# Layer with modulated norms, gated attention, state-space mixer and convolutional FFN

A Trainium2 kernel in Tile, and a series of changes to it. Each change is traced through the code, then its result is given.

The kernel normalises 512 tokens of width 1024, modulates them with a vector projected from `c`, and feeds the result to a state-space mixer and a three-branch gated attention, then to a gated FFN with a three-tap convolution. Most large projections split each fp32 operand into a high and a low F32R part and issue three matmuls per product in `mm3`, accumulating in PSUM tags "acc", "tr" and "ms". The state-space part works on 64 chunks of 8 tokens: GpSimd carries the state `X` from chunk to chunk, and TensorE applies the matrices `W`, `M` and `VV` inside the chunks. SBUF is divided into the pools `pc` and `p2`, open throughout, and `p1`, which `ctx1.close()` releases before `p3` opens for the FFN. Tiles of one tag share slots, and dependencies tracked on the tiles order DMA, TensorE, ScalarE, VectorE and GpSimd.

## The inputs

The reference program's inputs, by name, type and shape:

~~~text
x: float32 [1, 512, 1024]
c: float32 [1, 1024]
norm1_g: float32 [1, 1024]
norm2_g: float32 [1, 1024]
normf_g: float32 [1024]
w_ada: float32 [1, 1024, 6144]
b_ada: float32 [1, 6144]
w_in: float32 [1, 1024, 1816]
pe_k: float32 [1, 32, 64]
pe_v: float32 [1, 32, 64]
w_ck1: float32 [1, 2048, 256]
w_ck2: float32 [1, 256, 64]
w_cv1: float32 [1, 2048, 256]
w_cv2: float32 [1, 256, 64]
lam_re: float32 [1, 32, 64]
lam_im: float32 [1, 32, 64]
log_step: float32 [1, 32]
b_re: float32 [1, 32, 64, 16]
b_im: float32 [1, 32, 64, 16]
c_re: float32 [1, 32, 16, 64]
c_im: float32 [1, 32, 16, 64]
d_skip: float32 [1, 32, 16]
w_glu: float32 [1, 512, 512]
b_glu: float32 [1, 512]
attn_norm_g: float32 [1, 512]
ssm_norm_g: float32 [1, 512]
w_o: float32 [1, 1024, 1024]
w_up: float32 [1, 1024, 5632]
conv_w: float32 [1, 3, 5632]
conv_b: float32 [1, 5632]
w_down: float32 [1, 2816, 1024]
~~~

## The kernel

This version passes the check below.

~~~python
import math
from contextlib import ExitStack
import concourse.bass as bass
import concourse.tile as tile
from concourse import mybir
from concourse._compat import with_exitstack
F32 = mybir.dt.float32
F32R = mybir.dt.float32r
AF = mybir.ActivationFunctionType
ALU = mybir.AluOpType
PSUM = bass.MemoryType.PSUM
D = 1024
S = 512
NT = 4
KO = 8
H = 8
G = 32
PS = 64
C = 16
T = 8
NCH = 64
F = 2816
NP = F // 128
EPS = 1e-6
BIG = 1.0e30
GELU = 0.7978845608028654
E_REST = (math.e - 2.7182817459106445) / math.e
@with_exitstack
def tile_layer(ctx: ExitStack, tc: tile.TileContext, i, out: bass.AP, tap=None):
    nc = tc.nc
    V, A, P, PE = nc.vector, nc.scalar, nc.gpsimd, nc.tensor
    if tap is None:
        tap = lambda name, ap: None
    def bc(ap, *dims):
        return bass.AP(tensor=ap.tensor, offset=ap.offset, ap=[list(ap.ap[0])] + [[s, n] for s, n in dims])
    pp = ctx.enter_context(tc.tile_pool(name="psum", bufs=1, space=PSUM))
    pc = ctx.enter_context(tc.tile_pool(name="const", bufs=1))
    p2 = ctx.enter_context(tc.tile_pool(name="mid", bufs=1))
    ctx1 = ExitStack()
    p1 = ctx1.enter_context(tc.tile_pool(name="mixers", bufs=1))
    def acc(name):
        return pp.tile([128, 512], F32, tag="acc", name=name, bufs=4)
    def trp(name):
        return pp.tile([128, 512], F32, tag="tr", name=name, bufs=2)
    def msc(name):
        return pp.tile([128, 512], F32, tag="ms", name=name, bufs=2)
    def raw(name):
        return pc.tile([128, 1024], F32, tag="raw", name=name, bufs=4)
    def unit(name):
        return pc.tile([128, 2, 1024], F32R, tag="unit", name=name, bufs=4)
    def pt(shape, dt, name):
        return p1.tile(shape, dt, tag="pt", name=name, bufs=4)
    def f(ap):
        return ap.bitcast(F32)
    def split(hi, lo, src, eng):
        A.activation(hi, src, AF.Copy)
        eng.tensor_tensor(out=lo, in0=src, in1=f(hi), op=ALU.subtract)
    def weights(name, loads, n, eng):
        r = raw("r" + name)
        for dst, src in loads(r):
            nc.sync.dma_start(dst, src)
        u = unit("u" + name)
        split(u[:, 0, :n], u[:, 1, :n], r[:, :n], eng)
        return u
    def mm3(ps, w, m, start, stop):
        PE.matmul(ps, w[0], m[0], start=start, stop=False)
        PE.matmul(ps, w[0], m[1], start=False, stop=False)
        PE.matmul(ps, w[1], m[0], start=False, stop=stop)
    ident = pc.tile([128, 128], F32, name="ident")
    nc.sync.dma_start(ident, i["ident"])
    xt = p2.tile([128, NT, D], F32, tag="wv", name="xt")
    x_v = i["x"].rearrange("(t p) d -> p t d", p=128)
    for t in range(NT):
        nc.sync.dma_start(xt[:, t], x_v[:, t])
    cT = pc.tile([128, KO], F32, name="cT")
    nc.sync.dma_start(cT, i["c"].rearrange("(p k) -> p k", k=KO))
    rows = pt([108, 128], F32, "rows")
    r0 = 0
    col = {}
    for nm, n in (("norm1_g", 8), ("norm2_g", 8), ("b_ada", 48), ("attn_norm_g", 4), ("ssm_norm_g", 4),
                  ("b_glu", 4), ("pe_k", 16), ("pe_v", 16)):
        nc.sync.dma_start(rows[r0:r0 + n], i[nm].rearrange("(k p) -> k p", p=128))
        col[nm] = r0
        r0 += n
    mh = pc.tile([128, 1], F32, name="mh")
    P.memset(mh, -0.5)
    ones = pc.tile([128, 128], F32, name="ones")
    P.memset(ones, 1.0)
    def rsqrt(dst, src, scale, eps, name):
        v = p2.tile([128, 1], F32, tag="rs", name="v" + name, bufs=4)
        V.tensor_scalar(v, src, scale, eps, op0=ALU.mult, op1=ALU.add)
        P.tensor_tensor(out=dst, in0=v, in1=mh, op=ALU.pow)
    def ssq(src, name, eng=None):
        junk = raw("j" + name)
        q = p2.tile([128, 1], F32, tag="sq", name="q" + name, bufs=4)
        A.activation(junk, src, AF.Square, accum_out=q)
        return q
    cs = pc.tile([128, KO], F32, name="cs")
    A.activation(cs, cT, AF.Tanh, scale=0.5)
    V.scalar_tensor_tensor(cs, cs, 1.0, cT, op0=ALU.add, op1=ALU.mult)
    V.tensor_scalar(cs, cs, 0.5, None, op0=ALU.mult)
    xT = p1.tile([128, KO, S], F32, tag="q", name="xT")
    rs1 = pc.tile([128, NT], F32, name="rs1")
    for t in range(NT):
        q = ssq(xt[:, t], f"x{t}")
        rsqrt(rs1[:, t:t + 1], q, 1.0 / D, EPS, f"x{t}")
        V.tensor_scalar(xt[:, t], xt[:, t], rs1[:, t:t + 1], None, op0=ALU.mult)
        for hf in range(2):
            ps = trp(f"xT{t}{hf}")
            for k in range(4):
                PE.transpose(ps[:, k * 128:(k + 1) * 128], xt[:, t, (hf * 4 + k) * 128:(hf * 4 + k + 1) * 128], ident)
            A.activation(xT[:, hf * 4:hf * 4 + 4, t * 128:(t + 1) * 128], ps.rearrange("p (k n) -> p k n", k=4), AF.Copy)
    vt = pc.tile([128, 108], F32, name="vt")
    ps = msc("vt")
    PE.transpose(ps[:, :108], rows, ident[:108, :108])
    V.tensor_copy(vt, ps[:, :108])
    def vcol(nm, n, o=0):
        return vt[:, col[nm] + o:col[nm] + o + n]
    bsc = pc.tile([128, 2, KO], F32, name="bsc")
    V.tensor_scalar(bsc[:, 0], vcol("b_ada", 8, 8), 1.0, None, op0=ALU.add)
    V.tensor_scalar(bsc[:, 1], vcol("b_ada", 8, 32), 1.0, None, op0=ALU.add)
    ada_v = i["w_ada"].rearrange("(p k) n -> p k n", k=KO)
    def ada_acc(n0, name):
        a = p2.tile([128, 256], F32, tag="ada", name="a" + name, bufs=2)
        for hf in range(2):
            r = raw(f"ada{name}{hf}")
            nc.sync.dma_start(r.rearrange("p (k n) -> p k n", k=4), ada_v[:, hf * 4:hf * 4 + 4, n0:n0 + 256])
            for k in range(4):
                w = r[:, k * 256:(k + 1) * 256]
                ck = cs[:, hf * 4 + k:hf * 4 + k + 1]
                if hf == 0 and k == 0:
                    V.tensor_scalar(a, w, ck, None, op0=ALU.mult)
                else:
                    V.scalar_tensor_tensor(a, w, ck, a, op0=ALU.mult, op1=ALU.add)
        return a
    mod1 = pc.tile([128, 2, KO], F32, name="mod1")
    mod2 = pc.tile([128, 2, KO], F32, name="mod2")
    def modulation(mod, jj, sc0, sh0, norm, bi, name):
        for kind, n0 in ((0, sc0), (1, sh0)):
            a = ada_acc(n0 + jj * 256, f"{name}{jj}{kind}")
            ps = msc(f"m{name}{jj}{kind}")
            for e in range(2):
                PE.matmul(ps[:, e:e + 1], a[:, e * 128:(e + 1) * 128], ones[:, :1], start=True, stop=True)
            js = slice(2 * jj, 2 * jj + 2)
            if kind == 0:
                V.tensor_tensor(out=mod[:, 0, js], in0=ps[:, 0:2], in1=bsc[:, bi, js], op=ALU.add)
                V.tensor_tensor(out=mod[:, 0, js], in0=mod[:, 0, js], in1=vcol(norm, 8)[:, js], op=ALU.mult)
            else:
                o = sh0 // 128
                V.tensor_tensor(out=mod[:, 1, js], in0=ps[:, 0:2], in1=vcol("b_ada", 2, o + 2 * jj), op=ALU.add)
    win_v = i["w_in"].rearrange("(k p) n -> p k n", p=128)
    def win_unit(pieces, n, kk, eng, name):
        def loads(r):
            rv = r[:, :2 * n].rearrange("p (k n) -> p k n", k=2)
            res = []
            o = 0
            for c0, w in pieces:
                res.append((rv[:, :, o:o + w], win_v[:, 2 * kk:2 * kk + 2, c0:c0 + w]))
                o += w
            return res
        return weights(f"in{name}{kk}", loads, 2 * n, eng)
    hh = p2.tile([128, KO, S], F32R, tag="h", name="hh", bufs=2)
    hl = p2.tile([128, KO, S], F32R, tag="h", name="hl", bufs=2)
    zs = [acc(f"zs{s}") for s in range(4)]
    for jj in range(4):
        modulation(mod1, jj, 1024, 0, "norm1_g", 0, "a")
        u = win_unit([(1304, 512)], 512, jj, V, "s")
        for e in range(2):
            j = 2 * jj + e
            tmp = pt([128, S], F32, f"h{j}")
            V.tensor_scalar(tmp, xT[:, j], mod1[:, 0, j:j + 1], mod1[:, 1, j:j + 1], op0=ALU.mult, op1=ALU.add)
            split(hh[:, j], hl[:, j], tmp, V)
            for sp in range(4):
                w = [bc(x[:, j, sp:sp + 1], (4, 128)) for x in (hh, hl)]
                m = [u[:, x, e * 512:(e + 1) * 512] for x in range(2)]
                mm3(zs[sp], w, m, j == 0, j == KO - 1)
    tap("hh", f(hh))
    tap("hl", f(hl))
    gp = p2.tile([32, 24, 64], F32, tag="x", name="gp")
    n_gp = [0]
    def g64():
        n_gp[0] += 1
        return gp[:, n_gp[0] - 1]
    ls = pc.tile([32, 1], F32, name="ls")
    nc.sync.dma_start(ls, i["log_step"].rearrange("(g o) -> g o", o=1))
    lr, li = g64(), g64()
    nc.sync.dma_start(lr, i["lam_re"])
    nc.sync.dma_start(li, i["lam_im"])
    raws = p2.tile([32, 2, 2, 1024], F32, tag="zu", name="raws")
    for x, (nb, nm) in enumerate((("b_re", "c_re"), ("b_im", "c_im"))):
        nc.sync.dma_start(raws[:, 0, x], i[nb])
        nc.sync.dma_start(raws[:, 1].rearrange("g x n -> g (x n)").rearrange("g (c x p) -> g c x p", x=2, p=PS)[:, :, x],
                          i[nm].rearrange("g (c p) -> g c p", p=PS))
    step = pc.tile([32, 1], F32, name="step")
    eb = pc.tile([32, 1], F32, name="eb")
    P.memset(eb, math.e)
    P.tensor_tensor(out=step, in0=eb, in1=ls, op=ALU.pow)
    V.tensor_scalar(ls, ls, E_REST, 1.0, op0=ALU.mult, op1=ALU.add)
    V.tensor_tensor(out=step, in0=step, in1=ls, op=ALU.mult)
    mag, ang, nn, r_, sn, hs, cs_ = (g64() for _ in range(7))
    V.tensor_scalar(mag, lr, step, None, op0=ALU.mult)
    A.activation(mag, mag, AF.Tanh, scale=0.5)
    V.tensor_scalar(nn, mag, -1.0, 1.0, op0=ALU.mult, op1=ALU.add)
    V.reciprocal(nn, nn)
    V.scalar_tensor_tensor(mag, mag, 1.0, nn, op0=ALU.add, op1=ALU.mult)
    V.tensor_scalar(ang, li, step, None, op0=ALU.mult)
    MAGIC = 12582912.0
    V.tensor_scalar(nn, ang, 1.0 / (2 * math.pi), MAGIC, op0=ALU.mult, op1=ALU.add)
    V.tensor_scalar(nn, nn, MAGIC, None, op0=ALU.subtract)
    c1 = 6.28125
    c2 = 0.0019350051879882812
    c3 = 2 * math.pi - c1 - c2
    V.scalar_tensor_tensor(r_, nn, -c1, ang, op0=ALU.mult, op1=ALU.add)
    V.scalar_tensor_tensor(r_, nn, -c2, r_, op0=ALU.mult, op1=ALU.add)
    V.scalar_tensor_tensor(r_, nn, -c3, r_, op0=ALU.mult, op1=ALU.add)
    V.tensor_scalar(r_, r_, 3.1415925, -3.1415925, op0=ALU.min, op1=ALU.max)
    A.activation(sn, r_, AF.Sin)
    A.activation(hs, r_, AF.Sin, scale=0.5)
    V.tensor_tensor(out=hs, in0=hs, in1=hs, op=ALU.mult)
    V.tensor_scalar(cs_, hs, -2.0, 1.0, op0=ALU.mult, op1=ALU.add)
    pw = pt([32, T, 2, PS], F32, "pw")
    def tt(o, a, b, op, eng=None):
        (eng or V).tensor_tensor(out=o, in0=a, in1=b, op=op)
    ar, ai = pw[:, 0, 0], pw[:, 0, 1]
    tt(ar, mag, cs_, ALU.mult)
    tt(ai, mag, sn, ALU.mult)
    den, t1, t2, nr = g64(), g64(), g64(), g64()
    tt(den, lr, lr, ALU.mult)
    tt(t1, li, li, ALU.mult)
    tt(den, den, t1, ALU.add)
    V.reciprocal(den, den)
    V.tensor_scalar(nr, ar, 1.0, None, op0=ALU.subtract)
    ff = pt([32, 2, PS], F32, "ff")
    tt(t1, nr, lr, ALU.mult)
    tt(t2, ai, li, ALU.mult)
    tt(t1, t1, t2, ALU.add)
    tt(ff[:, 0], t1, den, ALU.mult)
    t3, t4 = g64(), g64()
    tt(t3, ai, lr, ALU.mult)
    tt(t4, nr, li, ALU.mult)
    tt(t3, t3, t4, ALU.subtract)
    tt(ff[:, 1], t3, den, ALU.mult)
    tmpp = pt([32, 2, 4, PS], F32, "tmpp")
    n = 1
    while n < T:
        m = min(n, T - n)
        o_ = [pw[:, n:n + m, x] for x in range(2)]
        a_ = [pw[:, 0:m, x] for x in range(2)]
        b_ = [bc(pw[:, n - 1, x], (0, m), (1, 64)) for x in range(2)]
        x0, x1 = tmpp[:, 0, :m], tmpp[:, 1, :m]
        tt(x0, a_[0], b_[0], ALU.mult)
        tt(x1, a_[1], b_[1], ALU.mult)
        tt(o_[0], x0, x1, ALU.subtract)
        tt(x0, a_[0], b_[1], ALU.mult)
        tt(x1, a_[1], b_[0], ALU.mult)
        tt(o_[1], x0, x1, ALU.add)
        n += m
    RI = p2.tile([128, 9, 2, G], F32, name="RI")
    Ff = p2.tile([128, 2, G], F32, name="Ff")
    ps = trp("ri")
    for t in range(T):
        PE.transpose(ps[:, t * 32:(t + 1) * 32], pw[:, t].rearrange("g x p -> g (x p)"), ident[:32, :32])
    PE.transpose(ps[:, 256:288], ff.rearrange("g x p -> g (x p)"), ident[:32, :32])
    for x in range(2):
        for d in range(2):
            src = ps[x * 64:x * 64 + 64]
            A.activation(RI[d * 64:d * 64 + 64, 1:, x], src[:, 0:256].rearrange("p (t g) -> p t g", g=32), AF.Copy)
            A.activation(Ff[d * 64:d * 64 + 64, x], src[:, 256:288], AF.Copy)
    C1, C2, Bb1, Bb2 = (p2.tile([128, G, C], F32, tag="bc", name=nm, bufs=4) for nm in ("C1", "C2", "Bb1", "Bb2"))
    B12 = pt([128, 2, G, C], F32, "B12")
    B1, B2 = B12[:, 0], B12[:, 1]
    for kind, d1, d2, s1, s2 in ((0, B1, B2, (1, 1), (-1, 1)), (1, C1, C2, (1, -1), (-1, -1))):
        ps = trp(f"bt{kind}")
        for c in range(C):
            in_ = bc(raws[:, 0, 0, c:c + 1], (C, 128)) if kind == 0 else bc(raws[:, 1, 0, 0:1], (1, 2048))[:, c * 128:(c + 1) * 128]
            PE.transpose(ps[:, c * 32:(c + 1) * 32], in_, ident[:32, :32])
        pv = ps.rearrange("p (c g) -> p g c", c=C)
        for x in range(2):
            a_, b_ = slice(x * 64, x * 64 + 64), slice(64 - x * 64, 128 - x * 64)
            A.activation(d1[a_], pv[a_], AF.Copy, scale=float(s1[x]))
            A.activation(d2[a_], pv[b_], AF.Copy, scale=float(s2[x]))
    def gb(ap):
        return bc(ap, (1, G), (0, C))
    tb = pt([128, G, C], F32, "tb")
    V.tensor_tensor(out=Bb1, in0=B1, in1=gb(Ff[:, 0]), op=ALU.mult)
    V.tensor_tensor(out=tb, in0=B2, in1=gb(Ff[:, 1]), op=ALU.mult)
    V.tensor_tensor(out=Bb1, in0=Bb1, in1=tb, op=ALU.add)
    V.tensor_tensor(out=Bb2, in0=B2, in1=gb(Ff[:, 0]), op=ALU.mult)
    V.tensor_tensor(out=tb, in0=B1, in1=gb(Ff[:, 1]), op=ALU.mult)
    V.tensor_tensor(out=Bb2, in0=Bb2, in1=tb, op=ALU.subtract)
    tap("Bb1", Bb1)
    tap("C1", C1)
    tap("RI", RI[:, 1:])
    def powers(dst, X1, X2, g0, ng, tau0, nt, tmp, eng):
        for op0, X, x, o in ((0, X1, 0, dst), (1, X2, 1, tmp)):
            r = bc(RI[:, tau0, x, g0], (1, ng), (64, nt), (0, C))
            v = bc(X[:, g0, 0], (C, ng), (0, nt), (1, C))
            eng.tensor_tensor(out=o, in0=r, in1=v, op=ALU.mult)
        eng.tensor_tensor(out=dst, in0=dst, in1=tmp, op=ALU.add)
    W = p2.tile([128, G, 128], F32, tag="wv", name="W")
    for gq in range(8):
        wbt = pt([128, 2, 4, T, C], F32, f"wb{gq}")
        wb, wt = wbt[:, 0], wbt[:, 1]
        P.tensor_copy(wb[:, :, 0], Bb1[:, gq * 4:gq * 4 + 4])
        powers(wb[:, :, 1:], Bb1, Bb2, gq * 4, 4, 1, T - 1, wt[:, :, 1:], P)
        ps = trp(f"W{gq}")
        for g in range(4):
            PE.transpose(ps[:, g * 128:(g + 1) * 128], wb[:, g].rearrange("p t c -> p (t c)"), ident)
        A.activation(W[:, gq * 4:gq * 4 + 4], ps.rearrange("p (g n) -> p g n", g=4), AF.Copy)
    tap("W", W)
    zu = p2.tile([128, 2, 2048], F32, tag="zu", name="zu")
    Z2 = zu[:, 0].rearrange("p (g r c) -> p g r c", r=4, c=C)
    for sp in range(4):
        src = zs[sp].rearrange("p (g c) -> p g c", c=C)
        if sp % 2:
            V.tensor_copy(Z2[:, :, 3 - sp], src)
        else:
            A.activation(Z2[:, :, 3 - sp], src, AF.Copy)
    U = zu[:, 1].rearrange("p (g k) -> p g k", k=NCH)
    for q in range(4):
        ps = trp(f"U{q}")
        for e in range(4):
            g = q * 8 + e * 2
            PE.transpose(ps[:, e * 128:(e + 1) * 128], Z2[:, g:g + 2].rearrange("p g r c -> p (g r c)"), ident)
        pv = ps.rearrange("p (e k s) -> p e k s", e=4, s=2)
        for g2 in range(2):
            for sh in range(2):
                dst = U[(1 - sh) * 64:(2 - sh) * 64, q * 8:q * 8 + 8].rearrange("p (e g) k -> p e g k", g=2)[:, :, g2]
                src = pv[g2 * 64:g2 * 64 + 64, :, :, sh]
                if sh:
                    V.tensor_copy(dst, src)
                else:
                    A.activation(dst, src, AF.Copy)
    X = p2.tile([128, NCH, 2, 16], F32, tag="x", name="X")
    P.memset(X[:, 0], 0.0)
    for q in range(4):
        ps = msc(f"L{q}")
        for e in range(8):
            PE.matmul(ps[:, e * 64:(e + 1) * 64], W[:, q * 8 + e], U[:, q * 8 + e], start=True, stop=True)
        gh, g0 = divmod(q * 8, 16)
        pv = ps.rearrange("p (g k) -> p k g", k=NCH)
        for x in range(2):
            src = pv[x * 64:(x + 1) * 64, 0:NCH - 1]
            dst = X[gh * 64:(gh + 1) * 64, 1:, x, g0:g0 + 8]
            A.activation(dst, src, AF.Copy)
    A4 = p2.tile([128, 2, 2, 16], F32, name="A4")
    for gh in range(2):
        hs_ = slice(gh * 64, gh * 64 + 64)
        for ro, ri, x, sg in ((0, 0, 0, 1.0), (0, 1, 1, -1.0), (1, 0, 1, 1.0), (1, 1, 0, 1.0)):
            V.tensor_scalar(A4[hs_, ro, ri], RI[hs_, T, x, gh * 16:gh * 16 + 16], sg, None, op0=ALU.mult)
    se = P
    for k in range(2, NCH):
        pr = p2.tile([128, 2, 2, 16], F32, tag="pr", name=f"pr{k}", bufs=2)
        ad = p2.tile([128, 2, 16], F32, tag="prs", name=f"ad{k}", bufs=2)
        se.tensor_tensor(out=pr, in0=A4, in1=bc(X[:, k - 1, 0], (0, 2), (16, 2), (1, 16)), op=ALU.mult)
        se.tensor_tensor(out=ad, in0=pr[:, :, 0], in1=pr[:, :, 1], op=ALU.add)
        se.tensor_tensor(out=X[:, k], in0=X[:, k], in1=ad, op=ALU.add)
    tap("X", X)
    rope_c = pc.tile([128, NT, 32], F32, name="rope_c")
    rope_s = pc.tile([128, NT, 32], F32, name="rope_s")
    nc.sync.dma_start(rope_c, i["rope_c"])
    nc.sync.dma_start(rope_s, i["rope_s"])
    def zmm(ps, us, n, t):
        for k in range(KO):
            u = us[k // 2]
            o = (k % 2) * n
            tk = slice(t * 128, (t + 1) * 128)
            mm3(ps[:, :n], (hh[:, k, tk], hl[:, k, tk]), (u[:, 0, o:o + n], u[:, 1, o:o + n]), k == 0, k == KO - 1)
    def rope(ps, blocks, b0, t, dst):
        c_ = bc(rope_c[:, t], (0, blocks), (0, 2), (1, 32))
        s_ = bc(rope_s[:, t], (0, blocks), (1, 32))
        z = ps[:, b0 * 64:(b0 + blocks) * 64].rearrange("p (b h d) -> p b h d", h=2, d=32)
        ta = pt([128, 2, blocks, 2, 32], F32, "rope")
        V.tensor_tensor(out=ta[:, 0], in0=z, in1=c_, op=ALU.mult)
        V.scalar_tensor_tensor(ta[:, 1, :, 0], z[:, :, 1], -1.0, s_, op0=ALU.mult, op1=ALU.mult)
        V.tensor_tensor(out=ta[:, 1, :, 1], in0=z[:, :, 0], in1=s_, op=ALU.mult)
        i0 = bc(ta[:, 0], (64, blocks), (0, 2), (1, 64))
        i1 = bc(ta[:, 1], (64, blocks), (0, 2), (1, 64))
        P.tensor_tensor(out=dst, in0=i0, in1=i1, op=ALU.add)
    KS = p1.tile([128, 2, 2, 1056], F32R, tag="ks", name="KS")
    E = p1.tile([128, 2, 2, 256], F32, tag="e", name="E")
    us = [win_unit([(640, 256), (512, 128), (1024, 128)], 512, kk, P, "k") for kk in range(4)]
    for t in range(NT):
        ps = acc(f"zk{t}")
        zmm(ps, us, 512, t)
        ko = pt([128, 8, 2, 64], F32, f"ko{t}")
        rope(ps, 6, 2, t, ko[:, 2:8])
        A.activation(ko[:, 0:2], bc(ps[:, 0:1], (64, 2), (0, 2), (1, 64)), AF.Copy)
        px = trp(f"kx{t}")
        for n, b in enumerate((2, 3, 6, 7)):
            PE.transpose(px[:, n * 128:(n + 1) * 128], ko[:, b].rearrange("p a d -> p (a d)"), ident)
        src = px.rearrange("p (b g n) -> p b g n", b=2, g=2)
        o = 32 + t * 256
        hi, lo = (bc(KS[:, 0, x, o:o + 1], (128, 2), (2112, 2), (1, 128)) for x in range(2))
        split(hi, lo, src, V)
        py = trp(f"ky{t}")
        for n, b in enumerate((4, 5, 0, 1)):
            PE.transpose(py[:, n * 128:(n + 1) * 128], ko[:, b].rearrange("p a d -> p (a d)"), ident)
        pv = py.rearrange("p (a n e) -> p a n e", a=4, e=2)
        for e in range(2):
            hs_ = slice(e * 64, e * 64 + 64)
            A.activation(E[hs_, :, :, t * 64:(t + 1) * 64].rearrange("p a g n -> p (a g) n"), pv[hs_, :, :, e], AF.Copy)
    VT = p1.tile([128, NT, 2, 2, 128], F32R, tag="vt", name="VT")
    GT = pc.tile([128, NT, H, 3], F32, name="GT")
    us = [win_unit([(896, 128), (1152, 152)], 280, kk, P, "v") for kk in range(4)]
    for t in range(NT):
        ps = acc(f"zv{t}")
        zmm(ps, us, 280, t)
        src = ps[:, 0:256].rearrange("p (b g d) -> p b g d", b=2, g=2)
        split(VT[:, t, :, :, 0:64], VT[:, t, :, :, 64:128], src, V)
        gv = GT[:, t].rearrange("p h b -> p (h b)")
        A.activation(gv, ps[:, 256:280], AF.Tanh, scale=0.5)
        V.tensor_scalar(gv, gv, 0.5, 0.5, op0=ALU.mult, op1=ALU.add)
    tap("GT", GT)
    tap("VT", f(VT))
    us = [win_unit([(0, 512)], 512, kk, P, "q") for kk in range(4)]
    QS = p1.tile([128, H, S], F32R, tag="q", name="QS")
    for t in range(NT):
        ps = acc(f"zq{t}")
        zmm(ps, us, 512, t)
        qo = pt([128, 8, 2, 64], F32, f"qo{t}")
        rope(ps, 8, 0, t, qo)
        for hf in range(2):
            px = trp(f"q{t}{hf}")
            for n in range(4):
                PE.transpose(px[:, n * 128:(n + 1) * 128], qo[:, hf * 4 + n].rearrange("p a d -> p (a d)"), ident)
            pv = px.rearrange("p (h n) -> p h n", h=4)
            dst = QS[:, hf * 4:hf * 4 + 4, t * 128:(t + 1) * 128]
            A.activation(dst, pv, AF.Copy)
            V.tensor_tensor(out=dst[64:128], in0=pv[64:128], in1=f(dst)[64:128], op=ALU.subtract)
    tap("QS", f(QS))
    VC = p1.tile([32, 2, 128], F32R, tag="vc", name="VC")
    V.memset(f(VC), 0.0)
    V.memset(f(KS)[:, :, :, 0:32], 0.0)
    w2k = raw("w2k")[:, :256].rearrange("p (k x n) -> p k x n", k=2, x=2)
    w2v = raw("w2v")[:, :128].rearrange("p (k n) -> p k n", k=2)
    for x in range(2):
        nc.sync.dma_start(w2k[:, :, x], i["w_ck2"].rearrange("(k p) n -> p k n", p=128))
    nc.sync.dma_start(w2v, i["w_cv2"].rearrange("(k p) n -> p k n", p=128))
    for kind, w1, pe in ((0, "w_ck1", "pe_k"), (1, "w_cv1", "pe_v")):
        AM = pt([128, 16, 2, 31], F32, f"am{kind}")
        ev = bc(E[:, kind, 0, 0:1], (1, 16), (256, 2), (8, 31))
        pv = bc(vcol(pe, 16), (1, 16), (0, 2), (0, 31))
        V.tensor_tensor(out=AM, in0=ev, in1=pv, op=ALU.add)
        wv_ = i[w1].rearrange("(m p) n -> p m n", p=128)
        ph = msc(f"hid{kind}")
        for q in range(4):
            r = raw(f"{w1}{q}")
            rv = r.rearrange("p (m n) -> p m n", m=4)
            nc.sync.dma_start(rv, wv_[:, q * 4:q * 4 + 4])
            for m in range(4):
                mm = q * 4 + m
                PE.matmul(ph[:62, :256], AM[:, mm].rearrange("p g n -> p (g n)"), rv[:, m], start=mm == 0, stop=mm == 15)
        hid = pt([62, 4, 256], F32, f"hd{kind}")
        gelu2(nc, hid[:, 0], ph[:62, :256], hid[:, 1], hid[:, 2], V)
        px = trp(f"ht{kind}")
        hT = pt([128, 2, 62], F32, f"hT{kind}")
        for k in range(2):
            PE.transpose(px[:, k * 62:(k + 1) * 62], hid[:, 0, k * 128:(k + 1) * 128], ident[:62, :62])
        V.tensor_copy(hT, px[:, :124].rearrange("p (k n) -> p k n", k=2))
        po = msc(f"co{kind}")
        if kind == 0:
            for k in range(2):
                PE.matmul(po[:, :62], w2k[:, k].rearrange("p x n -> p (x n)"), hT[:, k], start=k == 0, stop=k == 1)
            src = po[:, :62].rearrange("p (g n) -> p g n", g=2)
            A.activation(KS[:, :, 0, 0:31], src, AF.Copy, scale=0.5)
            V.scalar_tensor_tensor(KS[:, :, 1, 0:31], src, 0.5, f(KS)[:, :, 0, 0:31], op0=ALU.mult, op1=ALU.subtract)
        else:
            for g in range(2):
                for k in range(2):
                    PE.matmul(po[:31, g * 64:(g + 1) * 64], hT[:, k, g * 31:(g + 1) * 31], w2v[:, k], start=k == 0, stop=k == 1)
            src = po[:31, :128].rearrange("p (g n) -> p g n", g=2)
            A.activation(VC[:31, :, 0:64], src, AF.Copy, scale=0.5)
            V.scalar_tensor_tensor(VC[:31, :, 64:128], src, 0.5, f(VC)[:31, :, 0:64], op0=ALU.mult, op1=ALU.subtract)
    tap("KS", f(KS))
    tap("VC", f(VC))
    M = p2.tile([128, G, T, C], F32, tag="h", name="M", bufs=2)
    P.memset(M, 0.0)
    VV = p2.tile([128, G, T, C], F32, tag="wv", name="VV")
    for gq in range(8):
        gs = slice(gq * 4, gq * 4 + 4)
        wt = pt([128, 4, T, C], F32, f"vw{gq}")
        powers(VV[:, gs], C1, C2, gq * 4, 4, 1, T, wt, V if gq % 2 else P)
    dT = p1.tile([16, G], F32, tag="dT", name="dT")
    Dr = p1.tile([32, 16], F32, tag="Dr", name="Dr")
    nc.sync.dma_start(Dr, i["d_skip"])
    ps = trp("dT")
    PE.transpose(ps[:16, :32], Dr, ident[:32, :32])
    V.tensor_copy(dT, ps[:16, :32])
    for gq in range(8):
        gs = slice(gq * 4, gq * 4 + 4)
        ps = msc(f"K{gq}")
        for g in range(4):
            g_ = gq * 4 + g
            PE.matmul(ps[:16, g * 128:g * 128 + C], Bb1[:, g_], C1[:, g_], start=True, stop=True)
            PE.matmul(ps[:16, g * 128 + C:(g + 1) * 128], Bb1[:, g_], VV[:, g_, 0:T - 1].rearrange("p t c -> p (t c)"),
                      start=True, stop=True)
        kt = pt([16, 4, T, C], F32, f"kt{gq}")
        A.activation(kt.rearrange("p g t c -> p (g t c)"), ps[:16], AF.Copy)
        dg = p1.tile([16, 4, C], F32, tag="dg", name=f"dg{gq}", bufs=2)
        V.tensor_tensor(out=dg, in0=bc(dT[:, gs], (1, 4), (0, C)), in1=bc(ident[:16, 0:16], (0, 4), (1, C)), op=ALU.mult)
        V.tensor_tensor(out=kt[:, :, 0], in0=kt[:, :, 0], in1=dg, op=ALU.add)
        for r in range(T):
            nc.sync.dma_start(M[r * C:(r + 1) * C, gs, T - 1 - r:], kt[:, :, 0:r + 1])
    tap("M", M)
    XV = zu[:, 0].rearrange("p (g k) -> p g k", k=NCH)
    for gh in range(2):
        for x in range(2):
            A.activation(XV[x * 64:(x + 1) * 64, gh * 16:gh * 16 + 16],
                         X[gh * 64:(gh + 1) * 64, :, x].rearrange("p k g -> p g k"), AF.Copy)
    Y2 = p2.tile([128, T, 16, C], F32, tag="x", name="Y2")
    for gq in range(8):
        ps = msc(f"y{gq}")
        for e in range(4):
            g = gq * 4 + e
            o = ps[:64, e * 128:(e + 1) * 128]
            PE.matmul(o, U[:, g], M[:, g].rearrange("p t c -> p (t c)"), start=True, stop=False)
            PE.matmul(o, XV[:, g], VV[:, g].rearrange("p t c -> p (t c)"), start=False, stop=True)
        gh, g0 = divmod(gq * 4, 16)
        dst = Y2[gh * 64:(gh + 1) * 64, :, g0:g0 + 4]
        A.activation(dst, ps[:64].rearrange("p (g t c) -> p t g c", g=4, t=T), AF.Copy)
    ys = p2.tile([128, 2, NT, S], F32, tag="zu", name="ys")
    yy, sqs = ys[:, 0], ys[:, 1]
    for ct in range(4):
        gh, hf = divmod(ct, 2)
        hs_ = slice(gh * 64, gh * 64 + 64)
        ps = trp(f"yT{ct}")
        for t in range(T):
            PE.transpose(ps[:, t * 64:(t + 1) * 64], Y2[hs_, t, hf * 8:hf * 8 + 8].rearrange("p g c -> p (g c)"), ident[hs_, hs_])
        A.activation(yy[:, ct].rearrange("p (k t) -> p t k", t=T), ps.rearrange("p (t k) -> p t k", t=T), AF.Copy)
    tap("y", yy)
    yh = p2.tile([128, 2, NT, S], F32R, tag="wv", name="yh")
    for ct in range(4):
        ga = pt([128, 2, S], F32, f"ga{ct}")
        gelu2(nc, yy[:, ct], yy[:, ct], ga[:, 0], ga[:, 1], V)
        split(yh[:, 0, ct], yh[:, 1, ct], yy[:, ct], V)
    wg_v = i["w_glu"].rearrange("(k p) n -> p k n", p=128)
    us = [weights(f"glu{kk}", lambda r, kk=kk: [(r.rearrange("p (k n) -> p k n", k=2), wg_v[:, 2 * kk:2 * kk + 2])], 1024, P)
          for kk in range(2)]
    mixs = p2.tile([128, 2, NT, S], F32R, tag="h", name="mixs", bufs=2)
    hb = pc.tile([128, 12], F32, name="hb")
    V.tensor_scalar(hb[:, 0:4], vcol("b_glu", 4), 0.5, None, op0=ALU.mult)
    V.tensor_scalar(hb[:, 4:8], vcol("ssm_norm_g", 4), 0.25, None, op0=ALU.mult)
    sq_ps = msc("ssq_s")
    for n in range(4):
        ps = acc(f"glu{n}")
        for k in range(4):
            w = [us[k // 2][:, x, (k % 2) * 512 + n * 128:(k % 2) * 512 + (n + 1) * 128] for x in range(2)]
            mm3(ps, w, [yh[:, x, k] for x in range(2)], k == 0, k == 3)
        ga = pt([128, 2, S], F32, f"gb{n}")
        A.activation(ga[:, 0], ps, AF.Tanh, bias=hb[:, n:n + 1], scale=0.25)
        V.scalar_tensor_tensor(yy[:, n], ga[:, 0], 1.0, yy[:, n], op0=ALU.add, op1=ALU.mult)
        A.activation(mixs[:, 0, n], yy[:, n], AF.Copy, scale=hb[:, 4 + n:5 + n])
        V.scalar_tensor_tensor(mixs[:, 1, n], yy[:, n], hb[:, 4 + n:5 + n], f(mixs)[:, 0, n], op0=ALU.mult, op1=ALU.subtract)
    tap("y2", yy)
    A.activation(sqs, yy, AF.Square)
    r_s = pc.tile([128, NT], F32, name="r_s")
    for t in range(NT):
        for ct in range(4):
            PE.matmul(sq_ps[:, t:t + 1], sqs[:, ct, t * 128:(t + 1) * 128], ones[:, :1], start=ct == 0, stop=ct == 3)
        rsqrt(r_s[:, t:t + 1], sq_ps[:, t:t + 1], 1.0 / (16 * 512), EPS, f"s{t}")
    def gate_row(n0, name, pool, tag):
        g_ = pool.tile([128, D], F32, tag=tag, name=name)
        br = raw("b" + name)[:1]
        nc.sync.dma_start(br, i["b_ada"].rearrange("(o n) -> o n", o=1)[:, n0:n0 + D])
        for hf in range(2):
            ps = msc(f"{name}{hf}")
            for q in range(2):
                a = ada_acc(n0 + hf * 512 + q * 256, f"{name}{hf}{q}")
                o = ps[:, q * 256:(q + 1) * 256]
                PE.matmul(o, ones, a, start=True, stop=False)
                PE.matmul(o, ones[:1], br[:, hf * 512 + q * 256:hf * 512 + (q + 1) * 256], start=False, stop=True)
            A.activation(g_[:, hf * 512:(hf + 1) * 512], ps, AF.Copy)
        return g_
    gt1 = gate_row(2048, "gt1", p2, "x")
    tap("gt1", gt1)
    xr = p2.tile([128, NT, D], F32, tag="wv", name="xr")
    for t in range(NT):
        nc.sync.dma_start(xr[:, t], x_v[:, t])
    wo_v = i["w_o"].rearrange("(k p) n -> p k n", p=128)
    def residual(us, lhs, t, r, half):
        for nh in range(2):
            ps = acc(f"o{half}{t}{nh}")
            for k in range(4):
                mm3(ps, [lhs(x, k) for x in range(2)], [us[k][:, x, nh * 512:(nh + 1) * 512] for x in range(2)], k == 0, k == 3)
            n_ = slice(nh * 512, (nh + 1) * 512)
            tm = pt([128, 512], F32, f"ot{half}{t}{nh}")
            V.scalar_tensor_tensor(tm, ps, r, gt1[:, n_], op0=ALU.mult, op1=ALU.mult)
            P.tensor_tensor(out=xr[:, t, n_], in0=xr[:, t, n_], in1=tm, op=ALU.add)
    us = [weights(f"os{k}", lambda r, k=k: [(r, wo_v[:, 4 + k])], 1024, P) for k in range(4)]
    for t in range(NT):
        residual(us, lambda x, k: mixs[:, x, k, t * 128:(t + 1) * 128], t, r_s[:, t:t + 1], "s")
    for jj in range(4):
        modulation(mod2, jj, 4096, 3072, "norm2_g", 1, "b")
    dmask = pc.tile([128, 512], F32, name="dmask")
    cmask = pc.tile([128, NT, 32], F32, name="cmask")
    nc.sync.dma_start(dmask, i["dmask"])
    nc.sync.dma_start(cmask, i["cmask"])
    hg = hb[:, 8:12]
    V.tensor_copy(hg, vcol("attn_norm_g", 4))
    r_a = pc.tile([128, NT], F32, name="r_a")
    rs2 = pc.tile([128, NT], F32, name="rs2")
    Ss = p2.tile([128, 2, 2, 2, 512], F32, tag="h", name="Ss", bufs=2)
    us_a = [weights(f"oa{k}", lambda r, k=k: [(r, wo_v[:, k])], 1024, P) for k in range(4)]
    h2 = [None, None]
    for qt in range(NT):
        nk = 128 * (qt + 1)
        qs = slice(qt * 128, (qt + 1) * 128)
        oT = p1.tile([128, 4, 128], F32, tag="oT", name=f"oT{qt}", bufs=2)
        for g in range(2):
            mx = p1.tile([128, 4, 3], F32, tag="mx", name=f"mx{qt}{g}", bufs=2)
            sm = p1.tile([128, 4, 3], F32, tag="sm", name=f"sm{qt}{g}", bufs=2)
            sc = p1.tile([128, 4, 32], F32, tag="sc", name=f"sc{qt}{g}", bufs=2)
            for h4 in range(4):
                h = 4 * g + h4
                Sv = Ss[:, h4 // 2, h4 % 2]
                mp = p1.tile([128, 2, 2], F32, tag="mp", name=f"mp{qt}{h}", bufs=4)
                banks = [(0, 32, 1)] + ([(1, 288, min(2, qt))] if qt else []) + ([(2, 800, 1)] if qt == 3 else [])
                for b, k0, nch in banks:
                    n = nch * 256 + (32 if b == 0 else 0)
                    c0 = 0 if b == 0 else k0
                    ps = acc(f"sc{qt}{h}{b}")
                    for x in range(2):
                        PE.matmul(ps[:, :n], QS[:, h, qs], KS[:, g, x, c0:c0 + n], start=x == 0, stop=x == 1)
                    ch0 = (0, 1, 3)[b]
                    last = b == banks[-1][0]
                    mo = 384 - 128 * qt + 128 * ch0
                    if b == 0:
                        V.tensor_tensor_reduce(out=sc[:, h4], in0=ps[:, 0:32], in1=cmask[:, qt], scale=1.0, scalar=-0.5 * BIG,
                                               op0=ALU.add, op1=ALU.max, accum_out=mx[:, h4, 0:1])
                    for br in range(2):
                        base = (32 if b == 0 else 0) + br * 128
                        src = bc(ps[:, base:base + 1], (256, nch), (1, 128))
                        dst = Sv[:, br, ch0 * 128:(ch0 + nch) * 128].rearrange("p (c n) -> p c n", n=128)
                        msk = dmask[:, mo:mo + nch * 128].rearrange("p (c n) -> p c n", n=128)
                        init = -3.0e38 if b == 0 else mp[:, br, (b - 1) % 2:(b - 1) % 2 + 1]
                        ao = mx[:, h4, 1 + br:2 + br] if last else mp[:, br, b % 2:b % 2 + 1]
                        V.tensor_tensor_reduce(out=dst, in0=src, in1=msk, scale=1.0, scalar=init,
                                               op0=ALU.add, op1=ALU.max, accum_out=ao)
                V.tensor_scalar(mx[:, h4], mx[:, h4], -0.125, None, op0=ALU.mult)
                A.activation(sc[:, h4], sc[:, h4], AF.Exp, bias=mx[:, h4, 0:1], scale=0.125, accum_out=sm[:, h4, 0:1])
                for br in range(2):
                    A.activation(Sv[:, br, :nk], Sv[:, br, :nk], AF.Exp, bias=mx[:, h4, 1 + br:2 + br], scale=0.125,
                                 accum_out=sm[:, h4, 1 + br:2 + br])
            V.tensor_scalar(sm, sm, 1e-30, None, op0=ALU.max)
            V.reciprocal(sm, sm)
            V.tensor_tensor(out=sm, in0=sm, in1=GT[:, qt, 4 * g:4 * g + 4], op=ALU.mult)
            V.tensor_tensor(out=sc, in0=sc, in1=bc(sm[:, 0, 0:1], (3, 4), (0, 32)), op=ALU.mult)
            for h4 in range(4):
                for br in range(2):
                    ap = Ss[:, h4 // 2, h4 % 2, br, :nk]
                    s_ = sm[:, h4, 1 + br:2 + br]
                    if br == 0:
                        V.tensor_scalar(ap, ap, s_, None, op0=ALU.mult)
                    else:
                        A.activation(ap, ap, AF.Copy, scale=s_)
            po = msc(f"pv{qt}{g}")
            pc_ = trp(f"pc{qt}{g}")
            for h4 in range(4):
                PE.transpose(pc_[:32, h4 * 128:(h4 + 1) * 128], sc[:, h4], ident)
            pT = pt([32, 2, 512], F32R, f"pT{qt}{g}")
            split(pT[:, 0], pT[:, 1], pc_[:32], V)
            for x in range(2):
                PE.matmul(po, VC[:, g], pT[:, x], start=x == 0, stop=False)
            for kc in range(qt + 1):
                for br in range(2):
                    pc_ = trp(f"p{qt}{g}{kc}{br}")
                    for h4 in range(4):
                        PE.transpose(pc_[:, h4 * 128:(h4 + 1) * 128], Ss[:, h4 // 2, h4 % 2, br, kc * 128:(kc + 1) * 128], ident)
                    pT = pt([128, 2, 512], F32R, f"pt{qt}{g}{kc}{br}")
                    split(pT[:, 0], pT[:, 1], pc_, V)
                    for x in range(2):
                        PE.matmul(po, VT[:, kc, br, g], pT[:, x], start=False, stop=kc == qt and br == 1 and x == 1)
            tl = pt([64, 512], F32, f"tl{qt}{g}")
            A.activation(tl, po[64:128], AF.Copy)
            for e in range(2):
                dst = oT[e * 64:(e + 1) * 64, 2 * g:2 * g + 2]
                i0 = po[0:64].rearrange("p (c e n) -> p c e n", e=2, n=128)[:, :, e]
                i1 = tl.rearrange("p (c e n) -> p c e n", e=2, n=128)[:, :, e]
                V.tensor_tensor(out=dst, in0=i0, in1=i1, op=ALU.add)
        tap(f"oT{qt}", oT)
        sqa = pt([128, 4, 128], F32, f"sqa{qt}")
        A.activation(sqa, oT, AF.Square)
        pq = msc(f"ssqa{qt}")
        for ct in range(4):
            PE.matmul(pq[:, 0:1], sqa[:, ct], ones[:, :1], start=ct == 0, stop=ct == 3)
        rsqrt(r_a[:, qt:qt + 1], pq[:, 0:1], 1.0 / 512, EPS, f"a{qt}")
        mixa = p1.tile([128, 2, 4, 128], F32R, tag="e", name=f"mixa{qt}")
        for ct in range(4):
            A.activation(mixa[:, 0, ct], oT[:, ct], AF.Copy, scale=hg[:, ct:ct + 1])
            V.scalar_tensor_tensor(mixa[:, 1, ct], oT[:, ct], hg[:, ct:ct + 1], f(mixa)[:, 0, ct], op0=ALU.mult, op1=ALU.subtract)
        residual(us_a, lambda x, k: mixa[:, x, k], qt, r_a[:, qt:qt + 1], "a")
        if qt == 0:
            h2 = [p2.tile([128, KO, S], F32R, tag="h", name="h2h", bufs=2), p2.tile([128, KO, S], F32R, tag="zu", name="h2l")]
        q = ssq(xr[:, qt], f"y{qt}")
        rsqrt(rs2[:, qt:qt + 1], q, 1.0 / D, EPS, f"y{qt}")
        xn = pt([128, D], F32, f"xn{qt}")
        V.tensor_scalar(xn, xr[:, qt], rs2[:, qt:qt + 1], None, op0=ALU.mult)
        hx = pt([128, KO, 128], F32, f"hx{qt}")
        for hf in range(2):
            ps = trp(f"h2{qt}{hf}")
            for k in range(4):
                kk = hf * 4 + k
                PE.transpose(ps[:, k * 128:(k + 1) * 128], xn[:, kk * 128:(kk + 1) * 128], ident)
                if k % 2:
                    V.tensor_scalar(hx[:, kk], ps[:, k * 128:(k + 1) * 128], mod2[:, 0, kk:kk + 1], mod2[:, 1, kk:kk + 1],
                                    op0=ALU.mult, op1=ALU.add)
                else:
                    A.activation(hx[:, kk], ps[:, k * 128:(k + 1) * 128], AF.Identity, bias=mod2[:, 1, kk:kk + 1],
                                 scale=mod2[:, 0, kk:kk + 1])
        split(h2[0][:, :, qs], h2[1][:, :, qs], hx, V)
    tap("x1", xr)
    tap("h2", f(h2[0]))
    ctx1.close()
    p3 = ctx.enter_context(tc.tile_pool(name="ffn", bufs=1))
    crow = p3.tile([88, 2, 128], F32, name="crow")
    cv = p3.tile([128, 4, 2 * NP], F32, name="cv")
    nc.sync.dma_start(crow[:, 0], i["conv_w"].rearrange("(k p) -> k p", p=128)[0:88])
    nc.sync.dma_start(crow[0:44, 1], i["conv_w"].rearrange("(k p) -> k p", p=128)[88:132])
    nc.sync.dma_start(crow[44:88, 1], i["conv_b"].rearrange("(k p) -> k p", p=128))
    ps = trp("cv")
    for x in range(2):
        PE.transpose(ps[:, x * 88:(x + 1) * 88], crow[:, x], ident[:88, :88])
    V.tensor_copy(cv.rearrange("p a b -> p (a b)"), ps[:, :176])
    up_v = i["w_up"].rearrange("(k p) n -> p k n", p=128)
    gs = []
    for j in range(NP):
        us = []
        for kk in range(2):
            def loads(r, kk=kk):
                rv = r.rearrange("p (k s n) -> p k s n", k=4, s=2)
                return [(rv[:, :, s], up_v[:, 4 * kk:4 * kk + 4, s * F + j * 128:s * F + (j + 1) * 128]) for s in range(2)]
            us.append(weights(f"up{j}{kk}", loads, 1024, V))
        cvt = []
        for s in range(2):
            ps = acc(f"up{j}{s}")
            for k in range(KO):
                o = (k % 4) * 256 + s * 128
                mm3(ps, [us[k // 4][:, x, o:o + 128] for x in range(2)], [h2[x][:, k] for x in range(2)], k == 0, k == KO - 1)
            c_ = s * NP + j
            u_ = p3.tile([128, S], F32, tag=f"u{s}", name=f"u{j}{s}", bufs=2)
            A.activation(u_, ps, AF.Identity, bias=cv[:, 3, c_:c_ + 1], scale=cv[:, 2, c_:c_ + 1])
            V.scalar_tensor_tensor(u_[:, 1:], ps[:, :S - 1], cv[:, 1, c_:c_ + 1], u_[:, 1:], op0=ALU.mult, op1=ALU.add)
            V.scalar_tensor_tensor(u_[:, 2:], ps[:, :S - 2], cv[:, 0, c_:c_ + 1], u_[:, 2:], op0=ALU.mult, op1=ALU.add)
            cvt.append(u_)
        g_ = p3.tile([128, S], F32, tag="g", name=f"g{j}", bufs=NP)
        A.activation(cvt[0], cvt[0], AF.Silu)
        V.tensor_tensor(out=g_, in0=cvt[0], in1=cvt[1], op=ALU.mult)
        gs.append(g_)
    gt2 = gate_row(5120, "gt2", p2, "x")
    nf = p2.tile([128, D], F32, tag="zu", name="nf")
    nc.sync.dma_start(nf, bass.AP(tensor=i["normf_g"].tensor, offset=i["normf_g"].offset, ap=[[0, 128], [1, D]]))
    dn_v = i["w_down"].rearrange("(k p) n -> p k n", p=128)
    pd = [[None, None] for _ in range(NT)]
    mk = [acc, acc, acc, acc, trp, trp, msc, msc]
    TAIL = 3
    ghs = p2.tile([128, 4, 2, S], F32R, tag="h", name="ghs", bufs=2)
    tail = []
    def down(u, gh, t, j):
        for nh in range(2):
            if pd[t][nh] is None:
                pd[t][nh] = mk[2 * t + nh](f"dn{t}{nh}")
            mm3(pd[t][nh], [gh[:, x, t * 128:(t + 1) * 128] for x in range(2)],
                [u[:, x, nh * 512:(nh + 1) * 512] for x in range(2)], j == 0, j == NP - 1)
    for j in range(NP):
        u = weights(f"dn{j}", lambda r: [(r, dn_v[:, j])], 1024, V)
        gh = ghs[:, j % 4]
        split(gh[:, 0], gh[:, 1], gs[j], V)
        if j < NP - TAIL:
            for t in range(NT):
                down(u, gh, t, j)
        else:
            tail.append((u, gh, j))
    rs3 = pc.tile([128, NT], F32, name="rs3")
    for t in range(NT):
        for u, gh, j in tail:
            down(u, gh, t, j)
        for nh in range(2):
            n_ = slice(nh * 512, (nh + 1) * 512)
            tm = p3.tile([128, 512], F32, tag="fin", name=f"fin{t}{nh}", bufs=2)
            V.tensor_tensor(out=tm, in0=pd[t][nh], in1=gt2[:, n_], op=ALU.mult)
            V.tensor_tensor(out=xr[:, t, n_], in0=xr[:, t, n_], in1=tm, op=ALU.add)
        q = ssq(xr[:, t], f"z{t}")
        rsqrt(rs3[:, t:t + 1], q, 1.0 / D, EPS, f"z{t}")
        V.scalar_tensor_tensor(xr[:, t], xr[:, t], rs3[:, t:t + 1], nf, op0=ALU.mult, op1=ALU.mult)
        nc.sync.dma_start(out.rearrange("(t p) d -> p t d", p=128)[:, t], xr[:, t])
def gelu2(nc, dst, src, t0, t1, eng):
    nc.scalar.activation(t0, src, AF.Square)
    eng.tensor_scalar(t0, t0, 0.044715, 1.0, op0=ALU.mult, op1=ALU.add)
    eng.tensor_tensor(out=t0, in0=src, in1=t0, op=ALU.mult)
    nc.scalar.activation(t1, t0, AF.Tanh, scale=GELU)
    eng.scalar_tensor_tensor(dst, t1, 1.0, src, op0=ALU.add, op1=ALU.mult)
_FLAT = ("norm1_g", "norm2_g", "normf_g", "b_ada", "pe_k", "pe_v", "attn_norm_g", "ssm_norm_g", "b_glu", "conv_w",
         "conv_b", "c", "log_step")
_SHAPES = {"x": (S, D), "w_ada": (D, 6 * D), "w_in": (D, 1816), "w_ck1": (2048, 256), "w_ck2": (256, 64),
           "w_cv1": (2048, 256), "w_cv2": (256, 64), "lam_re": (G, PS), "lam_im": (G, PS), "b_re": (G, PS * C),
           "b_im": (G, PS * C), "c_re": (G, C * PS), "c_im": (G, C * PS), "d_skip": (G, C), "w_glu": (512, 512),
           "w_o": (D, D), "w_up": (D, 2 * F), "w_down": (F, D)}
def _constants():
    import numpy as np
    f4 = np.float32
    inv = np.power(10000.0, -np.arange(32) * 2.0 / 64)
    ang = np.arange(S)[:, None] * inv[None, :]
    lay = lambda a: np.ascontiguousarray(a.astype(f4).reshape(NT, 128, 32).transpose(1, 0, 2))
    q = np.arange(128)
    dmask = np.zeros((128, 512), f4)
    dmask[:, 384:] = np.where(q[None, :] <= q[:, None], 0.0, -BIG)
    t = np.arange(NT)[None, :, None] * 128 + q[:, None, None]
    n = np.arange(32)[None, None, :]
    cmask = np.where((n < 31) & (16 * n + 31 <= t), 0.0, -BIG).astype(f4)
    return {"ident": np.eye(128, dtype=f4), "rope_c": lay(np.cos(ang)), "rope_s": lay(np.sin(ang)), "dmask": dmask,
            "cmask": cmask}
def arrays_of(inputs):
    import numpy as np
    a = {}
    for k, v in inputs.items():
        v = np.asarray(v)
        a[k] = np.ascontiguousarray(v.reshape(-1) if k in _FLAT else v.reshape(_SHAPES[k]))
    a.update(_constants())
    return a
def kernel(**inputs):
    import concourse.bacc as _bacc
    from concourse.bass_utils import run_bass_kernel_spmd as _run
    nc = _bacc.Bacc("TRN2", target_bir_lowering=False, num_devices=1)
    arrays, aps = {}, {}
    for k, a in arrays_of(inputs).items():
        arrays[f"in_{k}_dram"] = a
        aps[k] = nc.dram_tensor(f"in_{k}_dram", a.shape, mybir.dt.from_np(a.dtype), kind="ExternalInput").ap()
    out = nc.dram_tensor("out_dram", (S, D), F32, kind="ExternalOutput").ap()
    with tile.TileContext(nc) as tc:
        tile_layer(tc, aps, out)
    r = _run(nc, [arrays], core_ids=[0])
    return r.results[0]["out_dram"].reshape(1, S, D)
~~~

## The check

Each version is built for the chip and then run in the instruction-level simulator with its race detector on. The run must end, and the outputs must be finite and agree with the reference within bounds. A version can fail by a data race (a PSUM bank conflict among them), a semaphore race, a deadlock, NaN or inf, wrong values, a read of memory that it has not written, or a refusal by the build. The simulator fills memory that was never written with NaN and refuses most reads of bytes that still belong to an earlier tile. Tile gives a tile its slot at its first write; tiles of one tag take their slots in the order in which the code first writes them, while other ready work may be reordered; a deadlock over slots is found when the kernel is built.

## Change 1, to the kernel above

~~~diff
--- before.py
+++ after.py
@@ -799,8 +799,8 @@
 def _constants():
     import numpy as np
     f4 = np.float32
-    inv = np.power(10000.0, -np.arange(32) * 2.0 / 64)
-    ang = np.arange(S)[:, None] * inv[None, :]
+    inv = np.power(f4(10000.0), -np.arange(32, dtype=f4) * f4(2.0) / f4(64))
+    ang = np.arange(S, dtype=f4)[:, None] * inv[None, :].astype(f4)
     lay = lambda a: np.ascontiguousarray(a.astype(f4).reshape(NT, 128, 32).transpose(1, 0, 2))
     q = np.arange(128)
     dmask = np.zeros((128, 512), f4)
~~~

The change computes `inv` and `ang` for the rope tables in float32 instead of double precision and leaves the device code as it is. Two things are to be checked: whether float32 rounding of angles up to position 511 keeps `rope_c` and `rope_s` within the bounds, and whether `lay` still delivers float32 arrays in the layout that the loads and `rope` expect.

In `inv` the exponent `-np.arange(32, dtype=f4) * f4(2.0) / f4(64)` is -k/32, exact in float32, so before the cosine and sine only `np.power` and the product in `ang` round. Column 0 has `inv` equal to 1, and its angles 0 to 511 are exact. In column 1 `inv` is near 0.75: one unit in the last place, 2^-24, times 511 gives 3.0e-5, and rounding a product near 383 adds 1.5e-5. Later columns have no larger error, and cosine and sine have slope at most 1, so each entry moves by under 5e-5. `rope` multiplies each entry into `z` without feedback. The softmax `AF.Exp` behind it has an error of up to 187 ULP over [-10, 10], 2.2e-5, by the Trainium skill's ScalarE page, which is the same order.

`lay` applies `a.astype(f4)`, reshapes (512, 32) to (4, 128, 32) and transposes to (128, 4, 32). Token 128·t + p lands in partition p, row t, which is where `rope_c[:, t]` reads it. Both sides of the `nc.sync` load are float32, so no cast is needed.

Verdict: it passes the check.

Result: the version passed the check.

## Change 2, to the kernel above

~~~diff
--- before.py
+++ after.py
@@ -671,7 +671,7 @@
                     split(pT[:, 0], pT[:, 1], pc_, V)
                     for x in range(2):
                         PE.matmul(po, VT[:, kc, br, g], pT[:, x], start=False, stop=kc == qt and br == 1 and x == 1)
-            tl = pt([64, 512], F32, f"tl{qt}{g}")
+            tl = p1.tile([64, 512], F32, tag="tl", name=f"tl{qt}{g}", bufs=2)
             A.activation(tl, po[64:128], AF.Copy)
             for e in range(2):
                 dst = oT[e * 64:(e + 1) * 64, 2 * g:2 * g + 2]
@@ -685,7 +685,7 @@
         for ct in range(4):
             PE.matmul(pq[:, 0:1], sqa[:, ct], ones[:, :1], start=ct == 0, stop=ct == 3)
         rsqrt(r_a[:, qt:qt + 1], pq[:, 0:1], 1.0 / 512, EPS, f"a{qt}")
-        mixa = p1.tile([128, 2, 4, 128], F32R, tag="e", name=f"mixa{qt}")
+        mixa = p1.tile([128, 2, 4, 128], F32R, tag="mixa", name=f"mixa{qt}", bufs=1)
         for ct in range(4):
             A.activation(mixa[:, 0, ct], oT[:, ct], AF.Copy, scale=hg[:, ct:ct + 1])
             V.scalar_tensor_tensor(mixa[:, 1, ct], oT[:, ct], hg[:, ct:ct + 1], f(mixa)[:, 0, ct], op0=ALU.mult, op1=ALU.subtract)
@@ -747,8 +747,8 @@
         A.activation(cvt[0], cvt[0], AF.Silu)
         V.tensor_tensor(out=g_, in0=cvt[0], in1=cvt[1], op=ALU.mult)
         gs.append(g_)
-    gt2 = gate_row(5120, "gt2", p2, "x")
-    nf = p2.tile([128, D], F32, tag="zu", name="nf")
+    gt2 = gate_row(5120, "gt2", pc, "gt")
+    nf = p2.tile([128, D], F32, tag="nf", name="nf")
     nc.sync.dma_start(nf, bass.AP(tensor=i["normf_g"].tensor, offset=i["normf_g"].offset, ap=[[0, 128], [1, D]]))
     dn_v = i["w_down"].rearrange("(k p) n -> p k n", p=128)
     pd = [[None, None] for _ in range(NT)]
~~~

The change gives `tl`, `mixa`, `gt2` and `nf` their own tags, with `gt2` moved to pool `pc`, instead of sharing the `pt`, `e`, `x` and `zu` slots. Two things are to be checked: whether `pc`, `p2` and `p1` with the added slots still fit together in SBUF, and whether each `tl` and `mixa` slot is rewritten only after its last reader.

`gate_row(5120, "gt2", pc, "gt")` adds a [128, 1024] F32 slot, 4 KiB per partition, to `pc`, and tag "nf" adds 4 KiB to `p2`. Tags "x" and "zu" do not shrink, because `X` needs 8 KiB and `zu` 16. `pc` holds 16 KiB of "raw", 32 of "unit", 4 of "gt" and 5.9 of small tiles: 57.9. `p2` holds 32 of "h", 16 of "wv", 16 of "zu", 8 of "x", 8 of "bc", 4 of "nf" and 5.75 of the rest: 89.75. The Trainium skill's SBUF page gives about 208 KiB usable, which leaves 60.3 for `p1`.

`p1` holds 16 KiB of "pt", 16 of "q", 16.5 of "ks", 8 of "vt", 4 of "e" (still needed by `E`), 4 of "oT", 1 of "vc" and 2.06 of small tiles: 67.56. "tl" adds two slots of 2 KiB and "mixa" one of 4: 75.56.

Reuse of the "tl" and "mixa" slots waits for their readers and is in order. The pool "mixers" is 15 KiB too large to be placed.

Verdict: the build refuses it.

Result: the version was refused by the build.

~~~text
ValueError: Not enough space for pool "mixers" with 75.5625 kb per partition, max_allocated=0 in MemoryType.SB. There was 60.1875 kb per partition left
  Pool allocated at kernel.py:40
  line 831, in kernel: tile_layer(tc, aps, out)
~~~

## Change 3, to the kernel above

~~~diff
--- before.py
+++ after.py
@@ -430,10 +430,10 @@
             V.tensor_tensor(out=dst[64:128], in0=pv[64:128], in1=f(dst)[64:128], op=ALU.subtract)
     tap("QS", f(QS))
     VC = p1.tile([32, 2, 128], F32R, tag="vc", name="VC")
-    V.memset(f(VC), 0.0)
-    V.memset(f(KS)[:, :, :, 0:32], 0.0)
-    w2k = raw("w2k")[:, :256].rearrange("p (k x n) -> p k x n", k=2, x=2)
-    w2v = raw("w2v")[:, :128].rearrange("p (k n) -> p k n", k=2)
+    V.memset(VC, 0.0)
+    V.memset(KS[:, :, :, 0:32], 0.0)
+    w2k = p1.tile([128, 2, 2, 64], F32, tag="w2k", name="w2k")
+    w2v = p1.tile([128, 2, 64], F32, tag="w2v", name="w2v")
     for x in range(2):
         nc.sync.dma_start(w2k[:, :, x], i["w_ck2"].rearrange("(k p) n -> p k n", p=128))
     nc.sync.dma_start(w2v, i["w_cv2"].rearrange("(k p) n -> p k n", p=128))
@@ -764,7 +764,7 @@
                 [u[:, x, nh * 512:(nh + 1) * 512] for x in range(2)], j == 0, j == NP - 1)
     for j in range(NP):
         u = weights(f"dn{j}", lambda r: [(r, dn_v[:, j])], 1024, V)
-        gh = ghs[:, j % 4]
+        gh = p3.tile([128, 2, S], F32R, tag="gh", name=f"gh{j}", bufs=4)
         split(gh[:, 0], gh[:, 1], gs[j], V)
         if j < NP - TAIL:
             for t in range(NT):
~~~

The change clears `VC` and `KS` without the F32 bitcast, gives `w2k` and `w2v` their own tiles in `p1`, and allocates each `gh` from a four-slot tag in `p3`. Two things are to be checked: whether `V.memset` may write the F32R tiles directly, and whether `p1` with the new weight tiles and `p3` with the `gh` slots each fit in SBUF beside `pc` and `p2`.

`VC` is declared `F32R`, and `V.memset(VC, 0.0)` hands MEMSET that access pattern as it is, with dtype float32r. The kernel's other direct writers of F32R tiles are `A.activation`, `tensor_tensor` and `scalar_tensor_tensor`; its memsets of such tiles went through `f`, which is `ap.bitcast(F32)`. MEMSET has no form that writes float32r. The bytes of 0.0 are the same in both types, but the instruction carries the dtype and is rejected for it. `V.memset(KS[:, :, :, 0:32], 0.0)` on the next line has the same fault.

At the second place, `p1` stood at 67.56 KiB per partition. `w2k` adds 1 KiB and `w2v` 0.5, so 69.06, while `pc` with 53.9 and `p2` with 85.75 leave 68.3 of about 208. Four `gh` slots of 4 KiB raise `p3` from 57.69 to 73.69. Both pools are too large. The memset is met first, since it is refused where its line is executed, while `p1` still gains tags such as "oT" and "mx" below it.

Verdict: the build refuses it.

Result: the version was refused by the build.

~~~text
AssertionError: memset: ap has dtype dt.float32r, which MEMSET cannot write (the compiler back end fails NEFF generation with NCC_IXCG864, an ISA check); memset a float32 bitcast of the access pattern instead, ap.bitcast(dt.float32), which fills it with the constant's float32 bits (a float32r matmul truncates the low 12 mantissa bits of whatever the tile holds)
  line 831, in kernel: tile_layer(tc, aps, out)
  line 433, in tile_layer: V.memset(VC, 0.0)
~~~

## Change 4, to the kernel above

~~~diff
--- before.py
+++ after.py
@@ -764,7 +764,7 @@
                 [u[:, x, nh * 512:(nh + 1) * 512] for x in range(2)], j == 0, j == NP - 1)
     for j in range(NP):
         u = weights(f"dn{j}", lambda r: [(r, dn_v[:, j])], 1024, V)
-        gh = ghs[:, j % 4]
+        gh = p3.tile([128, 2, S], F32R, tag="gh", name=f"gh{j}", bufs=4)
         split(gh[:, 0], gh[:, 1], gs[j], V)
         if j < NP - TAIL:
             for t in range(NT):
~~~

The change allocates each `gh` of the down projection as a tile of a four-slot tag in `p3` instead of indexing the four parts of `ghs`. Two things are to be checked: whether `p3` with the four `gh` slots beside the `NP` slots of `g_` fits in SBUF, and whether every `gh`, those held in `tail` included, keeps its slot until its last `down` has read it.

In `p3` tag "g" has `NP` = 22 slots of [128, 512] F32, 2 KiB per partition each: 44 KiB. Tags "u0", "u1" and "fin" have two such slots each, 12 KiB, and `crow` and `cv` take 1.69: 57.69 KiB. A `gh` of [128, 2, 512] F32R is 4 KiB, and `bufs=4` makes it 16, so `p3` needs 73.69 KiB.

`ctx1.close()` gives back `p1`, but `pc` and `p2` stay open. `pc` is 16 KiB of "raw", 32 of "unit" and 5.9 of small tiles: 53.9. `p2` is 32 of "h", 16 of "wv", 16 of "zu", 8 of "x", 8 of "bc" and 5.75 of the rest: 85.75. No longer using `ghs` returns nothing, because `hh` and `hl` fix "h" at two 16 KiB slots. Of the about 208 KiB that the Trainium skill's SBUF page calls usable, 68.3 are left, 5.3 too few.

The slot order is fine: `tail` holds j = 19, 20 and 21 in three of four slots, and no `gh` follows. The pool "ffn" cannot be placed.

Verdict: the build refuses it.

Result: the version was refused by the build.

~~~text
ValueError: Not enough space for pool "ffn" with 73.6875 kb per partition, max_allocated=0 in MemoryType.SB. There was 68.1875 kb per partition left
  Pool allocated at kernel.py:715
  line 831, in kernel: tile_layer(tc, aps, out)
~~~
